# A change to a kernel

A Trainium2 kernel in Tile. Each change is traced through the code before it is run; then its result is given, and at the end why.

## The inputs

From the reference program:

~~~python
D_MODEL = 1024
BATCH = 1
SEQ = 1024
DEPTH = 1
DEC_BATCH = 1
DEC_SEQ = 256
PAST_LEN = 128
D_PLE = 256
D_CONV = D_MODEL // 2
D_RWKV = D_MODEL // 2
HEAD_SIZE = 64
N_HEADS = D_RWKV // HEAD_SIZE
LORA_W = 64
LORA_A = 64
LORA_G = 128
D_FF = 11 * D_MODEL // 4
NORM_EPS = 1e-6
GN_EPS = HEAD_SIZE * 1e-5
IN_SIZES = (D_CONV, D_CONV, D_CONV, D_RWKV, D_RWKV, D_RWKV,
            LORA_W + LORA_A, LORA_W + LORA_A, LORA_G, D_MODEL, D_MODEL)
IN_COLS = sum(IN_SIZES)
kernel_name = 'hybrid_bidir_conv_rwkv7_encoder'
_drawn_inputs = setup_inputs
def setup_inputs(seed: int = 0) -> dict:
    key = jax.random.key(seed)
    ks = iter(jax.random.split(key, 48))
    L = DEPTH
    def nrm(shape, scale):
        return scale * jax.random.normal(next(ks), shape, jnp.float32)
    def gain(shape):
        return 1.0 + nrm(shape, 0.05)
    return {
        'x_prompt': nrm((BATCH, SEQ, D_MODEL), 1.0),
        'x_sample': nrm((DEC_BATCH, DEC_SEQ, D_MODEL), 1.0),
        'p_prompt': nrm((DEPTH, BATCH, SEQ, D_PLE), 1.0),
        'p_sample': nrm((DEPTH, DEC_BATCH, DEC_SEQ, D_PLE), 1.0),
        'norm_mix_pre': gain((L, D_MODEL)),
        'norm_mix_post': gain((L, D_MODEL)),
        'norm_ffn_pre': gain((L, D_MODEL)),
        'norm_ffn_post': gain((L, D_MODEL)),
        'norm_ple_post': gain((L, D_MODEL)),
        'w_in': nrm((L, D_MODEL, IN_COLS), D_MODEL ** -0.5),
        'conv_w': nrm((L, 3, D_CONV), 3 ** -0.5),
        'conv_b': nrm((L, D_CONV), 0.02),
        'w_branch_a': nrm((L, D_CONV, D_MODEL), D_CONV ** -0.5),
        'shift_mu': jax.random.uniform(next(ks), (L, 2, LORA_W + LORA_A), jnp.float32, 0.2, 0.8),
        'decay_w0': -3.0 + nrm((L, 2, D_RWKV), 1.5),
        'decay_w2': nrm((L, 2, LORA_W, D_RWKV), 0.1),
        'iclr_a0': nrm((L, 2, D_RWKV), 0.5),
        'iclr_a2': nrm((L, 2, LORA_A, D_RWKV), LORA_A ** -0.5),
        'gate_g2': nrm((L, LORA_G, D_RWKV), LORA_G ** -0.5),
        'k_k': 0.85 + nrm((L, D_RWKV), 0.05),
        'k_a': 1.0 + nrm((L, D_RWKV), 0.05),
        'r_k': nrm((L, N_HEADS, HEAD_SIZE), 0.1),
        'gn_w': gain((L, D_RWKV)),
        'gn_b': nrm((L, D_RWKV), 0.02),
        'w_branch_b': nrm((L, D_RWKV, D_MODEL), D_RWKV ** -0.5),
        'w_out': nrm((L, D_MODEL, D_MODEL), D_MODEL ** -0.5),
        'w_up': nrm((L, D_MODEL, 2 * D_FF), D_MODEL ** -0.5),
        'ffn_conv_w': nrm((L, 3, 2 * D_FF), 3 ** -0.5),
        'ffn_conv_b': nrm((L, 2 * D_FF), 0.02),
        'w_down': nrm((L, D_FF, D_MODEL), D_FF ** -0.5),
        'w_ple': nrm((L, D_PLE, D_MODEL), D_PLE ** -0.5),
        'w_ple_gate': nrm((L, D_MODEL, D_MODEL), D_MODEL ** -0.5),
    }
def setup_inputs(seed=0):
    import zlib
    import numpy as np
    out = dict(_drawn_inputs(seed))
    spreads = {}
    factors = {'conv_b': 4.466,
     'decay_w2': 3.699,
     'k_k': 3.633,
     'k_a': 3.395,
     'gn_w': 3.322,
     'gn_b': 8.0,
     'ffn_conv_b': 3.845}
    for name, (base, spread) in spreads.items():
        noise = np.random.default_rng([zlib.crc32(name.encode()), seed]).standard_normal(out[name].shape)
        drawn = base * np.exp(spread * noise) if base else spread * noise
        out[name] = __import__('jax').numpy.asarray(drawn.astype(out[name].dtype))
    for name, factor in factors.items():
        out[name] = (out[name] * factor).astype(out[name].dtype)
    return out
~~~

## The kernel

This version passes the check below. Parts that the changes do not touch are left out, as marked.

~~~python
import numpy as np
import concourse.bass as bass
import concourse.tile as tile
from concourse import mybir
F32 = mybir.dt.float32
F32R = mybir.dt.float32r
AF = mybir.ActivationFunctionType
ALU = mybir.AluOpType
PSUM = bass.MemoryType.PSUM
DRAM = bass.MemoryType.DRAM
D = 1024
T = 1280
NT = 10
NCH = 20
DC = 512
FF = 2816
TTS = ((0, 512), (512, 512), (1024, 256))
SEQS = ((0, 1024), (1024, 256))
EXPC = float(np.exp(-0.5))
# ... lines 20 to 23 left out
C_MS = (256, 320)
C_IND = 384
C_EARLY = C_IND + 2
C_SCAN = C_EARLY
C_BO = C_SCAN + 1300
C_WI = C_BO + 128
C_N = C_WI + 256
def constants():
    c = np.zeros((128, C_N), np.float32)
    p = np.arange(128)
    c[:, C_ID:C_ID + 128] = np.eye(128)
    s = (p % 64)[:, None]
    t = np.arange(64)[None, :]
    c[:, C_MQ[0]:C_MQ[0] + 64] = s <= t
    c[:, C_MS[0]:C_MS[0] + 64] = s < t
    c[:, C_MQ[1]:C_MQ[1] + 64] = s >= t
    c[:, C_MS[1]:C_MS[1] + 64] = s > t
    c[:, C_SCAN:C_SCAN + 1300] = (np.arange(1300) % 65 != 0)[None, :]
    wi = np.zeros((128, 8, 32))
    for r in range(4):
        for cc in range(8):
            wi[r * 32:(r + 1) * 32, cc, 4 * cc + r] = 1
    c[:, C_WI:C_WI + 256] = wi.reshape(128, 256)
    c[:, C_BO:C_BO + 128] = p[:, None] // 64 == p[None, :] // 64
    c[:64, C_IND] = 1
    c[64:, C_IND + 1] = 1
    return c
class B:
    def __init__(self, tc, I, O):
        self.tc, self.nc, self.I, self.O = tc, tc.nc, I, O
# ... lines 54 to 62 stand in the diff
        K, M = src.shape
        kt = K // 128
        raw = self.sb(pool, [128, kt, M], F32, "raw", raws)
        lo = self.sb(pool, [128, kt, M], F32R, tag + "l", bufs)
        hi = self.sb(pool, [128, kt, M], F32R, tag + "h", bufs)
        (dma or nc.sync).dma_start(raw, src.rearrange("(k p) m -> p k m", p=128))
        self.split(raw, hi, lo, lo_eng)
        return hi, lo
    def mm3(self, out, nk, st, mv, start=True, stop=True):
        nc = self.nc
        for k in range(nk):
            sh, sl = st(k)
            mh, ml = mv(k)
            nc.tensor.matmul(out, sh, mh, start=start and k == 0, stop=False)
            nc.tensor.matmul(out, sh, ml, start=False, stop=False)
            nc.tensor.matmul(out, sl, mh, start=False, stop=stop and k == nk - 1)
    def rsqrt(self, pool, ms, n, tag):
        nc = self.nc
        s = self.sb(pool, [128, n], F32, tag + "s")
        nc.scalar.activation(s, ms, AF.Sqrt)
        return self.newton(pool, ms, s, n, tag, nc.vector)
    def newton(self, pool, ms, s, n, tag, V):
        r = self.sb(pool, [128, n], F32, tag + "r")
        V.reciprocal(r, s)
        q = self.sb(pool, [128, n], F32, tag + "q")
        V.tensor_tensor(q, r, r, ALU.mult)
        V.tensor_tensor(q, q, ms, ALU.mult)
        V.tensor_scalar(q, q, -0.5, 1.5, ALU.mult, ALU.add)
        o = self.sb(pool, [128, n], F32, tag + "o")
        V.tensor_tensor(o, r, q, ALU.mult)
        return o
    def rms(self, pool, x, junk, tag):
# ... lines 95 to 98 left out
        nc.vector.tensor_scalar(ms, ss, 1.0 / D, 1e-6, ALU.mult, ALU.add)
        return self.rsqrt(pool, ms, 1, tag)
def build(tc, I, O, dbg=None, upto=99):
    b = B(tc, I, O)
    nc = tc.nc
    sb = b.sb
    V, A, G, PE, SP = nc.vector, nc.scalar, nc.gpsimd, nc.tensor, nc.sync
    def tok(name, i, n=1):
        if i < 8:
            return I[name + "_prompt"][0, i * 128:(i + n) * 128, :]
        return I[name + "_sample"][0, (i - 8) * 128:(i - 8 + n) * 128, :]
# ... lines 110 to 112 left out
    def dump(name, ap):
        if dbg is not None and name in dbg:
            SP.dma_start(dbg[name], ap)
    open_pools = {}
    def pool(name, bufs=1, space=None, side=None):
        kw = {}
        if space is not None:
            kw["space"] = space
        if side is not None:
            kw["side"] = side
        cm = tc.tile_pool(name=name, bufs=bufs, **kw)
        p = cm.__enter__()
        open_pools[id(p)] = cm
        return p
    def close(*ps):
        for p in ps:
            open_pools.pop(id(p)).__exit__(None, None, None)
    dr = pool("dr", 1, DRAM)
    dram = lambda shape, tag: dr.tile(shape, F32, name=tag, tag=tag)
    d_in = [dram([DC, NT, 386], f"d_in{d}") for d in range(2)]
    d_kr = dram([DC, NT, 256], "d_kr")
    IN = dict(L=(0, 130), kd=(130, 258), nb=(258, 386), kk=(386, 514), r=(514, 642))
    d_v, d_g = dram([2, T, 256], "d_v"), dram([2, T, 256], "d_g")
    d_y = [dram([2, T, 256], f"d_y{d}") for d in range(2)]
    d_ob = dram([T, DC], "d_ob")
    d_yc = dram([DC, T], "d_yc")
    d_th = [dram([D, T], "d_thc"), dram([D, T], "d_thr")]
    d_x1 = dram([T, D], "d_x1")
    cp = pool("cp")
    cst = sb(cp, [128, C_EARLY], F32, "cst")
    ident = cst[:, C_ID:C_ID + 128]
    ind = cst[:, C_IND:C_IND + 2]
    bon = sb(cp, [128, NT, 8], F32, "bon")
    up = pool("up", side="left")
    U = sb(up, [128, 8, 2, T], F32R, "U")
    class Pin:
        def __init__(self, e):
            self.e = e
        def __getattr__(self, nm):
            f = getattr(self.e, nm)
            return lambda *a, **k: tc.keep_in_program_order(f(*a, **k))
    free = PE, V, A, G, SP
    PE, V, A, G, SP = (Pin(e) for e in free)
    pmm = pool("pmm", 2, PSUM)
    pt = pool("pt", 2, PSUM)
    psm = pool("psm", 1, PSUM)
    wp = pool("wp", 1, side="right")
    wq = pool("wq", 1, side="right")
    p1 = pool("p1", 1, side="right")
    PADS = (1, 513, 1027)
    SEQP = ((1, 1024), (1027, 256))
    ucm = lambda t0, n: (lambda k: (U[:, k, 0, t0:t0 + n], U[:, k, 1, t0:t0 + n]))
    def w_in(off, m=128):
        return I["w_in"][0, :, off:off + m]
    def mm3(out, st_, mv, k, last):
        (sh, sl), (mh, ml) = st_, mv
        PE.matmul(out, sh, mh, start=k == 0, stop=False)
        PE.matmul(out, sh, ml, start=False, stop=False)
        PE.matmul(out, sl, mh, start=False, stop=k == last)
    sides = []
    soon = []
    def side(fs):
        sides.extend(fs)
    def run_side(n=1000, qs=(soon, sides)):
        for q in qs:
            while q and n > 0:
                q.pop(0)()
                n -= 1
    class Block:
# ... lines 182 to 184 left out
        def load(self, _):
            self.raw = sb(wp, [128, 8, 128], F32, "raw", 2)
            SP.dma_start(self.raw, w_in(self.off).rearrange("(k p) m -> p k m", p=128))
        def split(self, _):
            self.w = sb(wp, [128, 8, 128], F32R, "wh", 2), sb(wp, [128, 8, 128], F32R, "wl", 2)
            A.copy(self.w[0], self.raw)
            yield
            V.tensor_tensor(self.w[1], self.raw, self.w[0].bitcast(F32), ALU.subtract)
        def units(self):
            hi, lo = self.w
            if self.begin:
                self.begin()
            for (t0, n), po in zip(TTS, PADS):
                ps = sb(pmm, [128, 512], F32, "mm")[:, 0:n]
                for k in range(8):
                    mm3(ps, (hi[:, k, :], lo[:, k, :]), ucm(t0, n)(k), k, 7)
                    yield n / 512 * 0.65
                self.evac(ps, t0, n, po)
            if self.done:
                self.done()
    class VBlock:
# ... lines 206 to 208 left out
        def load(self, kb):
            src = I["w_in"][0, :, OFF["v"]:OFF["v"] + DC].rearrange("(k p) (h q v) -> q k p h v", p=128, q=2, v=64)[self.par]
            raw = sb(wp, [128, 4, 256], F32, "raw", 2)
            for k in range(4):
                SP.dma_start(raw[:, k, :].rearrange("p (h v) -> p h v", v=64), src[kb * 4 + k])
            self.raw.append(raw)
        def split(self, kb):
            if kb == 0:
                hi, lo = sb(wp, [128, 4, 256], F32R, "wh", 2), sb(wp, [128, 4, 256], F32R, "wl", 2)
            elif self.par == 0:
                hi, lo = sb(wq, [128, 4, 256], F32R, "cvy"), sb(wq, [128, 4, 256], F32R, "cvp")
            else:
                hl = sb(wk, [128, 2, 4, 256], F32R, "ZL2")
                hi, lo = hl[:, 0], hl[:, 1]
            A.copy(hi, self.raw[kb])
            yield
            V.tensor_tensor(lo, self.raw[kb], hi.bitcast(F32), ALU.subtract)
            self.w.append((hi, lo))
        def units(self):
            for i2 in range(5):
                ps = sb(pmm, [128, 2, 256], F32, "mm")
                for j in range(2):
                    tk = slice((2 * i2 + j) * 128, (2 * i2 + j + 1) * 128)
                    for k in range(8):
                        hi, lo = self.w[k // 4]
                        mm3(ps[:, j, :], (U[:, k, 0, tk], U[:, k, 1, tk]), (hi[:, k % 4, :], lo[:, k % 4, :]), k, 7)
                        yield 0.33
                vt = sb(wq, [128, 2, 256], F32, "gth", 2)
                A.copy(vt, ps)
                SP.dma_start(d_v[self.par, i2 * 256:(i2 + 1) * 256, :].rearrange("(j p) m -> p j m", p=128), vt)
    class Fill:
        def __init__(self, items, left):
            self.items, self.at, self.cur, self.debt = items, 0, None, 0.0
            self.left = left
            self.q = [(x, p) for x in items for p in range(x.parts)]
# ... lines 244 to 250 left out
        def split_next(self):
            if self.ns < len(self.q):
                x, p = self.q[self.ns]
                yield from x.split(p)
                self.ns += 1
                self.load_next()
        def unit(self):
            if self.cur is None:
                self.cur = self.items[self.at].units()
                self.at += 1
                nxt = self.items[self.at].parts if self.at < len(self.items) else 0
                self.todo = [self.split_next() for _ in range(nxt)]
                self.n = 0
            t = next(self.cur, None)
            x = self.items[self.at - 1]
# ... lines 266 to 273 left out
            self.left -= t
            return t
        def prepare(self):
            if next(self.todo[0], self) is self:
                self.todo.pop(0)
# ... lines 279 to 282 left out
        def step(self):
            t = self.unit()
            if t is not None:
                self.debt -= t
                self.since += t
                if self.since > 0.6:
                    run_side(1)
                    self.since = 0.0
        def until(self, n):
            while self.at < n or (self.at == n and self.cur is not None):
                self.step()
            self.debt = 0.0
    zs, ks, kks, kns, S1 = {}, {}, {}, {}, {}
    def z_block(d):
        def begin():
            S1["z"] = sb(p1, [128, 1284], F32, "t5", 3)
            for c in (0, 1025, 1026, 1283):
                G.memset(S1["z"][:, c:c + 1], 0.0)
        def ev(ps, t0, n, po):
            A.copy(S1["z"][:, po:po + n], ps)
        def done():
            z = S1["z"]
            zl, zh = sb(p1, [128, T], F32R, f"zl{d}"), sb(p1, [128, T], F32R, f"zh{d}")
            z32 = sb(p1, [128, T], F32, "o5", 4)
            fs = []
            for (s0, n), (po, _) in zip(SEQS, SEQP):
                sh = po - 1 if d == 0 else po + 1
                fs += [lambda s0=s0, n=n, po=po, sh=sh: V.tensor_tensor(z32[:, s0:s0 + n], z[:, sh:sh + n], z[:, po:po + n], ALU.subtract),
                       lambda s0=s0, n=n, po=po: V.scalar_tensor_tensor(z32[:, s0:s0 + n], z32[:, s0:s0 + n], pc("shift_mu", d), z[:, po:po + n], ALU.mult, ALU.add)]
            fs += [lambda: A.activation(z32[0:64, :], z32[0:64, :], AF.Tanh),
                   lambda: A.copy(zh, z32),
                   lambda: V.tensor_tensor(zl, z32, zh.bitcast(F32), ALU.subtract)]
            side(fs)
            zs[d] = (zh, zl)
        return Block(OFF["zf" if d == 0 else "zb"], ev, begin, done)
    def gd_block():
        def begin():
            S1["g32"] = sb(p1, [128, T], F32, "t5", 3)
        def ev(ps, t0, n, po):
            A.activation(S1["g32"][:, t0:t0 + n], ps, AF.Tanh, scale=0.5)
        def done():
            g = S1["g32"]
            gh, gl = sb(p1b, [128, T], F32R, "k", 2), sb(p1b, [128, T], F32R, "gl")
            S1["g"] = gh, gl
            side([lambda: V.tensor_scalar(g, g, 0.5, 0.5, ALU.mult, ALU.add),
                  lambda: A.copy(gh, g),
                  lambda: V.tensor_tensor(gl, g, gh.bitcast(F32), ALU.subtract)])
        return Block(OFF["gd"], ev, begin, done)
    def g_out(i):
        gh, gl = S1["g"]
        tk = slice(i * 128, (i + 1) * 128)
        ps = sb(pt, [128, DC], F32, "tp")
        mm3(ps, (gh[:, tk], gl[:, tk]), S1["g2"], 0, 0)
        gt = sb(wq, [128, DC], F32, "gth", 2)
        A.copy(gt, ps)
        SP.dma_start(d_g[:, tk, :].rearrange("q t m -> t q m"), gt.rearrange("t (q m) -> t q m", q=2))
    def k_block(hp):
        def begin():
            ks[hp] = sb(p1b, [128, T], F32, "k", 2)
        def ev(ps, t0, n, po):
            A.copy(ks[hp][:, t0:t0 + n], ps)
        def done():
            kk = kks[hp] = sb(p1b, [128, T], F32, "kk", 1)
            sq = S1["sq"] = sb(p1, [128, T], F32, "t5", 3)
            side([lambda: V.tensor_scalar(kk, ks[hp], pc("k_k", hp), None, ALU.mult),
# ... lines 348 to 350 left out
    def kk_norm(hp):
        ps = sb(psm, [128, 3 * 512], F32, "sm")
        for t0, n in TTS:
            PE.matmul(ps[:, t0:t0 + n], cs1[:, 1300:1428], S1["sq"][:, t0:t0 + n], start=True, stop=True)
        n2 = kns[hp] = sb(p1, [128, T], F32, "t5", 3)
        V.tensor_scalar(n2, ps[:, 0:T], 1e-24, None, ALU.max)
        side([lambda t=t: V.reciprocal(n2[:, t:t + 320], n2[:, t:t + 320]) for t in range(0, T, 320)])
        side([lambda: V.tensor_tensor(n2, n2, kks[hp], ALU.mult)])
    def r_block(hp):
        def begin():
            S1["r"] = sb(p1, [128, T], F32, "o5", 4)
        def ev(ps, t0, n, po):
            A.copy(S1["r"][:, t0:t0 + n], ps)
        def done():
            x = S1["r"]
            rk = S1["rk"] = sb(p1, [128, T], F32, "t5", 3)
            side([lambda: to_in(0, "r", hp, x),
# ... lines 368 to 375 left out
    def lora(d, hp, which):
        hs, rows = slice(hp * 128, (hp + 1) * 128), slice(64 * which, 64 * which + 64)
        run_side()
        ps = sb(psm, [128, 3 * 512], F32, "sm")
        for t0, n in TTS:
            mm3(ps[:, t0:t0 + n], (lw[d][0][rows, hs], lw[d][1][rows, hs]), (zs[d][0][rows, t0:t0 + n], zs[d][1][rows, t0:t0 + n]), 0, 0)
        if which == 0:
            L = sb(p1, [128, NCH, 65], F32, "o5", 4)
            lo = 1 if d == 0 else 0
            z0 = 0 if d == 0 else 64
            G.memset(L[:, :, z0:z0 + 1], 0.0)
            A.activation(L[:, :, lo:lo + 64], ps[:, 0:T].rearrange("p (c t) -> p c t", t=64), AF.Tanh,
                         bias=half[:, 4 * d + hp:4 * d + hp + 1], scale=0.5)
# ... lines 389 to 431 left out
    items = [z_block(0), z_block(1), gd_block()]
# ... lines 433 to 439 left out
    left = sum(x.us for x in items)
    first_branch = len(items)
    TAIL = 15.0
    MG, U2, xss = [], [], {}
    br = {}
    class Branch:
# ... lines 446 to 449 left out
            self.raw = sb(wp, [128, 4, 128], F32, "raw", 2)
            SP.dma_start(self.raw, I[("w_branch_a", "w_branch_b")[self.which]][0, :, self.j * 128:(self.j + 1) * 128].rearrange("(k p) m -> p k m", p=128))
        def split(self, _):
            self.w = sb(wp, [128, 4, 128], F32R, "wh", 2), sb(wp, [128, 4, 128], F32R, "wl", 2)
            A.copy(self.w[0], self.raw)
            yield
            V.tensor_tensor(self.w[1], self.raw, self.w[0].bitcast(F32), ALU.subtract)
# ... lines 457 to 466 left out
                ps = sb(pmm, [128, 512], F32, "mm")[:, 0:n]
# ... lines 468 to 485 left out
    class Out:
# ... lines 487 to 490 left out
            raw = sb(wp, [128, 2, 512], F32, "raw", 2)
            SP.dma_start(raw, I["w_out"][0, p * 256:p * 256 + 256, self.h * 512:self.h * 512 + 512].rearrange("(k p) m -> p k m", p=128))
            self.raw.append(raw)
        def split(self, p):
            if p % 2 == 0:
                tg = ("yc", "ob")[self.h] + str(p // 2)
                br["wo", self.h, p // 2] = sb(ab, [128, 4, 512], F32R, tg + "h"), sb(ab, [128, 4, 512], F32R, tg + "l")
            hi, lo = (t[:, 2 * (p % 2):2 * (p % 2) + 2, :] for t in br["wo", self.h, p // 2])
            A.copy(hi, self.raw[p])
            yield
            V.tensor_tensor(lo, self.raw[p], hi.bitcast(F32), ALU.subtract)
# ... lines 502 to 510 left out
    def half_out(i, h):
        q = min(i // 4, 2)
        tk = slice(i * 128 - TTS[q][0], (i + 1) * 128 - TTS[q][0])
        hs = slice(h * 512, (h + 1) * 512)
        ps = sb(pm4, [128, 512], F32, "m", 6)
        for k in range(8):
            hi, lo = br["wo", h, k // 4]
# ... lines 518 to 527 left out
    def x1(i):
# ... lines 529 to 552 left out
    def to_u2(i):
        while ("x1", i) not in br:
            run_side(1)
        q = min(i // 4, 2)
        if q == len(U2):
            U2.append(sb(gp, [128, 8, 2, TTS[q][1]], F32R, f"MG{q}"))
        tk = slice(i * 128 - TTS[q][0], (i + 1) * 128 - TTS[q][0])
        for j in range(2):
            ps = sb(pmm, [128, 4, 128], F32, "mm")
            for k in range(4):
                PE.transpose(ps[:, k, :], xss[i][:, (4 * j + k) * 128:(4 * j + k + 1) * 128], ident)
                yield 0.11
            uh = U2[q][:, 4 * j:4 * j + 4, 0, tk]
            A.copy(uh, ps)
            V.tensor_tensor(U2[q][:, 4 * j:4 * j + 4, 1, tk], ps, uh.bitcast(F32), ALU.subtract)
# ... lines 568 to 577 left out
    fill = Fill(items, left)
# ... lines 579 to 592 left out
        A.activation(xs, X0[i], AF.Square, accum_out=ss)
# ... lines 594 to 597 left out
    def scale(i):
# ... lines 599 to 619 left out
        raw = sb(p0, [128, DC], F32, "sm", 2)
# ... lines 621 to 627 left out
    for i in range(NT):
# ... lines 629 to 631 left out
        pss = []
# ... lines 633 to 641 left out
        for j, (ps, uh) in enumerate(pss):
# ... lines 643 to 653 left out
        if i in (7, 8, 9):
            name, raw = smalls[i - 7]
            hi, lo = sb(p1, [128, DC], F32R, name + "h"), sb(p1, [128, DC], F32R, name + "l")
# ... lines 657 to 694 left out
    wg = pool("wg", 1, side="right")
# ... lines 696 to 700 left out
    MT = [sb(wk, [128, 8, 64], F32, f"MT{i}") for i in range(2)]
# ... lines 702 to 721 left out
    def a_prep(n):
# ... lines 723 to 725 left out
        S = st[n]
# ... lines 727 to 730 left out
        K = S["K"] = sb(wk, [128, 8, 128], F32, "K", 1)
        L = LS[n % 3]
# ... lines 733 to 736 left out
        fs = [lambda: A.activation(u4(Pi), ld["L"][:, :, :, inc], AF.Exp, scale=EXPC / 2),
# ... lines 738 to 746 left out
    def a_gram(n, par, h):
        d, g = steps[n]
        S = st[n]
# ... lines 750 to 753 left out
        ps = sb(pg, [128, 4, 128], F32, "g")
# ... lines 755 to 768 left out
        ps = sb(pg, [128, 8, 64], F32, "g")
# ... lines 770 to 776 left out
    def b_inv(n):
        d, g = steps[n]
        S = st[n]
        Ut = S["U"]
        W = S["W"] = sb(wk, [128, 8, 32], F32, "W", 2)
# ... lines 782 to 796 left out
    def b_back(n):
        d, g = steps[n]
        S = st[n]
        Mt, W = MT[n % 2], S["W"]
        c1, c2, r1, r2 = quads(d)
        dW = dr.tile([32, 32, 32], F32, name="dW", tag="dW", bufs=2)
        for r in range(4):
            SP.dma_start(dW.rearrange("u (c r) j -> r u c j", r=4)[r], W[r * 32:(r + 1) * 32])
# ... lines 805 to 811 left out
    def b_d(n):
        d, g = steps[n]
        c1, c2, r1, r2 = quads(d)
        Dm = st[n]["D"] = sb(wk, [128, 8, 32], F32, "Dm", 1)
        for par in range(2):
            V.transpose(Dm[r1[par]], MT[n % 2][r1[par], :, c1])
    def b_x2(n):
        d, g = steps[n]
        S = st[n]
        c1, c2, r1, r2 = quads(d)
        ps = sb(pa, [128, 8, 32], F32, "x")
        X2 = S["X2"] = sb(wk, [128, 8, 32], F32, "X2", 1)
        for par in range(2):
            for u in range(8):
                PE.matmul(ps[r2[par], u, :], S["AT"][r1[par], u, c2], S["D"][r1[par], u, :], start=True, stop=True)
        for par in range(2):
            A.copy(X2[r2[par]], ps[r2[par]])
    def b_m21(n):
# ... lines 830 to 832 left out
        ps = sb(pa, [128, 8, 32], F32, "x")
        for par in range(2):
            for u in range(8):
                PE.matmul(ps[r1[par], u, :], S["X2"][r2[par], u, :], Mt[r2[par], u, c2], start=True, stop=True)
        for par in range(2):
            A.copy(Mt[r1[par], :, c2], ps[r1[par]])
    def chunks(n):
        return (0, 1) if steps[n][0] == 0 else (1, 0)
    def c_p1(n, ci):
        S, c = st[n], chunks(n)[ci]
        SV, L = S["SV"], LS[n % 3]
# ... lines 844 to 847 left out
        for par in range(2):
            rw, co = halves[par], par * 64
            for hp in range(4):
                PE.matmul(ps1[rw, hp, :], L[:, par, 2 * hp + c, :], SV[:, c, par, hp, :], start=True, stop=True)
        R = S["R"] = sb(wk, [128, 4, 64], F32, "R", 1)
        A.copy(R[0:64], ps1[0:64])
        V.tensor_copy(R[64:128], ps1[64:128])
        psy = S["psy"] = sb(pa, [128, 4, 64], F32, "y")
        for par in range(2):
            rw, ow, qo = halves[par], halves[1 - par], (1 - par) * 64
            for hp in range(4):
                PE.matmul(psy[ow, hp, :], L[rw, 2, 2 * hp + c, :], SV[rw, c, par, hp, :], start=hp == 0, stop=False, skip_group_check=True)
        Sc = S["Sc"] = sb(wk, [128, 4, 64], F32, "Sc", 2)
        for par in range(2):
            A.copy(Sc[halves[par]], SV[halves[par], c, par])
    def c_sa(n, ci):
# ... lines 864 to 866 left out
        for par in range(2):
            rw = halves[par]
            for hp in range(4):
                PE.matmul(ps2[rw, hp, :], Mt[rw, 2 * hp + c, :], S["R"][rw, hp, :], start=True, stop=True)
        A.copy(SV[0:64, c, 0], ps2[0:64])
        V.tensor_copy(SV[64:128, c, 1], ps2[64:128])
    def c_z(n, ci):
# ... lines 874 to 878 left out
        if not (ci == 1 and n in (7, 9, 17, 19)):
            ps3 = sb(pa, [128, 4, 64], F32, "p3")
            nSV, nc_ = (SV, order[1]) if ci == 0 else (st[n + 1]["SV"], chunks(n + 1)[0])
            for par in range(2):
                rw, co = halves[par], par * 64
                for hp in range(4):
                    PE.matmul(ps3[rw, hp, :], Zl[:, par, 2 * hp + c, co:co + 64], SV[:, c, par, hp, :], start=True, stop=True)
            V.tensor_tensor(Sc, ps3, Sc, ALU.add)
# ... lines 887 to 889 left out
        for par in range(2):
            ow, qo = halves[1 - par], (1 - par) * 64
            for hp in range(4):
                PE.matmul(psy[ow, hp, :], Zl[:, par, 2 * hp + c, qo:qo + 64], SV[:, c, par, hp, :], start=False, stop=hp == 3, skip_group_check=True)
        if ci == 0:
            S["Y"] = sb(wk, [128, 2, 4, 64], F32, "Y", 1)
        A.copy(S["Y"][:, c], psy)
# ... lines 897 to 899 left out
    gnw, gnb = sb(wg, [128, DC], F32, "gnw"), sb(wg, [128, DC], F32, "gnb")
    for t, nm in ((gnw, "gn_w"), (gnb, "gn_b")):
        for par in range(2):
            SP.dma_start(t[:, par * 256:(par + 1) * 256].rearrange("p (h v) -> p h v", v=64),
                         I[nm][0].rearrange("(h p v) -> p h v", p=2, v=64)[par].unsqueeze(0).broadcast_to((128, 4, 64)))
    def gn_load(g):
        tk = slice(g * 128, (g + 1) * 128)
        ya, yb = sb(wq, [128, 2, DC], F32, "cvp"), sb(wq, [128, 2, DC], F32, "cvy")
        t4 = ya[:, 0], ya[:, 1], yb[:, 0], yb[:, 1]
        for t, src in zip(t4, (d_y[0], d_y[1], d_v, d_g)):
            SP.dma_start(t.rearrange("t (q m) -> t q m", q=2), src[:, tk, :].rearrange("q t m -> t q m"))
        return t4
    def group_norm(g, t4):
        tk = slice(g * 128, (g + 1) * 128)
# ... lines 914 to 916 left out
        V.tensor_tensor(y, y, y2, ALU.add)
        yield
        mean = sb(wg, [128, 8], F32, "gm", 2)
        V.tensor_reduce(mean, h8(y), mybir.AxisListType.X, ALU.add)
        V.tensor_scalar(mean, mean, 1.0 / 64, None, ALU.mult)
        yield
        V.tensor_tensor(h8(y), h8(y), bc(mean), ALU.subtract)
        A.activation(y2, y, AF.Square)
        yield
        yield
        var = sb(wg, [128, 8], F32, "gv", 2)
        V.tensor_reduce(var, h8(y2), mybir.AxisListType.X, ALU.add)
        V.tensor_scalar(var, var, 1.0 / 64, 64e-5, ALU.mult, ALU.add)
        s = sb(wg, [128, 8], F32, "grs")
        A.activation(s, var, AF.Sqrt)
        V.tensor_tensor(h8(v), h8(v), bc(bon[:, g, :]), ALU.mult)
        yield
        rs = b.newton(wg, var, s, 8, "gr", V)
        yield
        V.tensor_tensor(h8(y), h8(y), bc(rs), ALU.mult)
        yield
        V.tensor_tensor(y, y, gnw, ALU.mult)
        yield
        V.tensor_tensor(y, y, gnb, ALU.add)
        yield
        V.tensor_tensor(y, y, v, ALU.add)
        yield
        pq = lambda t: t.rearrange("t (p h v) -> t p h v", p=2, v=64)
        V.tensor_tensor(y2.rearrange("t (h p v) -> t p h v", p=2, v=64), pq(y), pq(q), ALU.mult)
        SP.dma_start(d_ob[tk, :], y2)
    load_x(0)
    go(18.0)
    side(a_prep(0))
    run_side()
# ... lines 951 to 960 left out
    side(a_prep(1))
    go(11.0)
    run_side()
# ... lines 964 to 974 left out
    side(a_prep(2))
# ... lines 976 to 980 left out
    fill.until(13)
# ... lines 982 to 985 left out
    def gap(us, g=0):
        k = max(1, round(us / 0.8))
        for _ in range(k):
            fill.run(us * share / k)
            if g:
                next(gn, None)
    for n in range(N):
        share = max(0.0, fill.left - TAIL) / (N - n) / 18.6
# ... lines 994 to 1000 left out
        run_side()
# ... lines 1002 to 1026 left out
        side(a_prep(n + 3))
# ... lines 1028 to 1034 left out
        for _ in gn:
            pass
# ... lines 1037 to 1039 left out
    close(wk, pa, pg)
    pt = pool("pt3", 2, PSUM)
    ab = pool("ab", 1, side="right")
    pair = lambda nm, n: (sb(ab, [128, 4, n], F32R, nm + "h"), sb(ab, [128, 4, n], F32R, nm + "l"))
    br[0] = [pair(f"yc{q}", n) for q, (t0, n) in enumerate(TTS)]
    br[1] = [pair(f"ob{q}", n) for q, (t0, n) in enumerate(TTS)]
    def stage_yc(i):
        yc = sb(ab, [128, T], F32, "aj", 3)
        SP.dma_start(yc, d_yc[i * 128:(i + 1) * 128, :])
        fs = []
        for q, (t0, n) in enumerate(TTS):
            fs += [lambda q=q, t0=t0, n=n: A.copy(br[0][q][0][:, i, :], yc[:, t0:t0 + n]),
                   lambda q=q, t0=t0, n=n: V.tensor_tensor(br[0][q][1][:, i, :], yc[:, t0:t0 + n], br[0][q][0][:, i, :].bitcast(F32), ALU.subtract)]
        return fs
    def rest(gen):
        return [lambda: next(gen, None) for _ in range(12)]
    ycs = [stage_yc(i) for i in range(3)]
    go(4.0)
    side(ycs[0] + [lambda: ycs.append(stage_yc(3))] + ycs[1] + [lambda: load_ob(0, 2)] + ycs[2] + [lambda: load_ob(2, 2)])
    side(rest(group_norm(gl_g, gl_t)) + [lambda: load_ob(4, 4), lambda: side(ycs[3])])
    obs = {}
    def load_ob(i, n):
        while n > 0:
            if i < 4 or i == 6:
                o = sb(ab, [128, T], F32, "aj", 3) if i < 4 else sb(wq, [128, T], F32, "cvp")
                w, ts = 2, (o[:, 0:512], o[:, 512:1024])
            else:
                w, ts = 1, (sb(wq, [128, DC], F32, "gth", 2) if i > 7 else sb(wg, [128, DC], F32, ("gnw", "gnb")[i % 2]),)
            for j, t in enumerate(ts):
# ... lines 1069 to 1071 left out
    def stage_ob(i):
        q = min(i // 4, 2)
        tk = slice(i * 128 - TTS[q][0], (i + 1) * 128 - TTS[q][0])
        ps = sb(pt, [128, 4, 128], F32, "tp")
        for k in range(4):
            PE.transpose(ps[:, k, :], obs[i][:, k * 128:(k + 1) * 128], ident)
        hi, lo = (t[:, :, tk] for t in br[1][q])
        A.copy(hi, ps)
        V.tensor_tensor(lo, ps, hi.bitcast(F32), ALU.subtract)
    fill.until(first_branch)
    run_side()
    close(up)
    gp = pool("gp", 1, side="left")
    fcol = sb(gp, [128, 176], F32, "fcol")
    MG += [sb(gp, [128, 8, 2, n], F32R, f"MG{q}") for q, (t0, n) in enumerate(TTS)]
    br["i", 0, 0].gate()
    load_ob(8, 2)
    br["i", 1, 0].gate()
    go(1.5)
    for i in range(NT):
        stage_ob(i)
        if i == 1:
            br["i", 0, 1].gate()
        if i == 3:
            br["i", 0, 2].gate()
        if i == 7:
            br["i", 1, 1].gate()
        go(0.9)
    fill.until(first_out - 4)
    gpost, gffn = sb(ab, [128, D], F32, "yc2h"), sb(ab, [128, D], F32, "yc2l")
    fill.until(first_out - 1)
    SP.dma_start(gpost, I["norm_mix_post"].broadcast_to((128, D)))
    SP.dma_start(gffn, I["norm_ffn_pre"].broadcast_to((128, D)))
# ... lines 1105 to 1213 stand in the diff
            m["p"] = sb(wp, [128, 256], F32, "raw", 2)
            SP.dma_start(m["p"], I["p_prompt"][0, 0, toks(i), :] if i < 8 else I["p_sample"][0, 0, toks(i - 8), :])
            m["x"] = sb(p5, [128, D], F32, "h", 3)
            SP.dma_start(m["x"], d_x1[toks(i), :])
    def squares(i, nm, x):
        ss = M[i][nm] = sb(fp, [128, 1], F32, nm + "ss", 2)
        A.activation(sb(p5, [128, D], F32, "raw"), x, AF.Square, accum_out=ss)
    def root(i, nm, eps):
        ms, s = sb(fp, [128, 1], F32, nm + "ms", 2), sb(fp, [128, 1], F32, nm + "s", 2)
        V.tensor_scalar(ms, M[i][nm], 1.0 / D, eps, ALU.mult, ALU.add)
        A.activation(s, ms, AF.Sqrt)
        M[i][nm] = ms, s
    def to_x2(i):
        x2, rs = f[:, i, :], b.newton(fp, *M[i]["n3"], 1, "n3", V)
        V.scalar_tensor_tensor(x2, x2, rs, gf, ALU.mult, ALU.mult)
        V.tensor_tensor(x2, x2, M[i]["x"], ALU.add)
    def transposed(src, nk, dst):
        for j in range(0, nk, 4):
            n = min(4, nk - j)
            ps = sb(pm, [128, 4, 128], F32, "tp", 2)[:, 0:n]
            for k in range(n):
                PE.transpose(ps[:, k, :], src[:, (j + k) * 128:(j + k + 1) * 128], ident)
            A.copy(dst[:, j:j + n, 0, :], ps)
# ... lines 1237 to 1245 stand in the diff
        for h in range(2):
# ... lines 1247 to 1252 stand in the diff
            hs = slice(h * 512, (h + 1) * 512)
            ps = sb(pm, [128, 512], F32, f"p{h}")
            prod(ps, 2, lambda k: (pT[:, k, 0, :], pT[:, k, 1, :]), lambda k: (wpe[:, 0, k, hs], wpe[:, 1, k, hs]))
            V.scalar_tensor_tensor(t[:, hs], t[:, hs], 1.0, ps, ALU.add, ALU.mult)
    def finish(i):
        t, rs = M[i]["t"], b.newton(fp, *M[i]["n4"], 1, "n4", V)
# ... lines 1259 to 1287 stand in the diff
        if i > 0:
            squares(i - 1, "n4", M[i - 1]["t"])
            root(i - 1, "n4", 4e-6)
        if i + 1 < NT:
# ... lines 1292 to 1298 stand in the diff
        if i + 1 < NT:
# ... lines 1300 to 1306 stand in the diff
        'w_branch_a', 'shift_mu', 'decay_w0', 'decay_w2', 'iclr_a0', 'iclr_a2', 'gate_g2',
        'k_k', 'k_a', 'r_k', 'gn_w', 'gn_b', 'w_branch_b', 'w_out', 'w_up', 'ffn_conv_w',
        'ffn_conv_b', 'w_down', 'w_ple', 'w_ple_gate']
_OUTS = [('y_prompt', (1, 1024, 1024)), ('y_sample', (1, 256, 1024))]
def kernel(**inputs):
    import concourse.bacc as bacc
    from concourse.bass_utils import run_bass_kernel_spmd
    nc = bacc.Bacc("TRN2", target_bir_lowering=False, num_devices=1, dynamic_dma_scratch_size=SCRATCH)
    arrays, I, O = {}, {}, {}
    for name in _INS:
        a = np.ascontiguousarray(inputs[name])
        arrays[f"in_{name}"] = a
        I[name] = nc.dram_tensor(f"in_{name}", a.shape, mybir.dt.from_np(a.dtype), kind="ExternalInput").ap()
    c = constants()
    arrays["in_consts"] = c
    I["consts"] = nc.dram_tensor("in_consts", c.shape, F32, kind="ExternalInput").ap()
    for name, shape in _OUTS:
        O[name] = nc.dram_tensor(f"out_{name}", shape, F32, kind="ExternalOutput").ap()
    with tile.TileContext(nc) as tc:
        build(tc, I, O)
    r = run_bass_kernel_spmd(nc, [arrays], core_ids=[0])
    return tuple(r.results[0][f"out_{name}"] for name, _ in _OUTS)
~~~

## The check

Each version is built for the chip and then run in the instruction-level simulator with its race detector on. The run must end, and the outputs must be finite and agree with the reference within bounds. A version can fail by a data race, a semaphore race, a deadlock, NaN or inf, wrong values, a read of memory that it has not written, or a refusal by the build. The simulator fills memory that was never written with NaN and refuses most reads of bytes that still belong to an earlier tile. Tile gives a tile its slot at its first write; tiles of one tag take their slots in the order in which the code first writes them, while other ready work may be reordered; a deadlock over slots is found when the kernel is built.

## Change 1, to the kernel above

~~~diff
--- before.py
+++ after.py
@@ -54,9 +54,9 @@
     def sb(self, pool, shape, dt=F32, tag=None, bufs=None):
         kw = {} if bufs is None else dict(bufs=bufs)
         return pool.tile(shape, dt, name=tag, tag=tag, **kw)
-    def split(self, x, hi, lo, lo_eng=None):
+    def split(self, x, hi, lo, lo_eng=None, hi_eng=None):
         nc = self.nc
-        nc.scalar.copy(hi, x)
+        (hi_eng or nc.scalar).copy(hi, x)
         (lo_eng or nc.vector).tensor_tensor(lo, x, hi.bitcast(F32), ALU.subtract)
     def weight(self, pool, src, tag, bufs, lo_eng=None, raws=2, dma=None):
         nc = self.nc
@@ -1105,109 +1105,169 @@
     fill.until(first_out)
     close(pt)
     pm4 = pool("pm4", 6, PSUM)
-    for _ in range(3):
-        sb(pm4, [128, 512], F32, "m", 6)
     for i in range(2):
         load_res(i)
     br["junk"] = sb(wp, [128, D], F32, "wh", 2)
-    fill.until(len(items))
-    run_side()
-    for i in (8, 9):
-        for _ in to_u2(i):
-            pass
-    PE, V, A, G, SP = free
-    dump("x1", d_x1)
-    close(ab, wg, wq, pm4)
-    pm5 = pool("pm5", 2, PSUM)
-    pm, pd = pm5, pmm
-    fp = pool("fp", 1, side="left")
-    p5 = pool("p5", 1, side="right")
+    fill.until(len(items) - 4)
+    NK, NB = FF // 128, 2 * FF // 128
+    NG = NK // 2
+    W, H, acts, wds = {}, {}, {}, {}
+    cbs = [kb + v * NK for kb in range(NK) for v in range(2)]
+    def load_up(n):
+        if n < NB:
+            W[n] = sb(wp, [128, 8, 128], F32, "raw", 2)
+            SP.dma_start(W[n], I["w_up"][0, :, cbs[n] * 128:cbs[n] * 128 + 128].rearrange("(k p) m -> p k m", p=128))
+    def split_up(n):
+        if n < NB:
+            raw = W[n]
+            hi, lo = W[n] = sb(wp, [128, 8, 128], F32R, "wh", 2), sb(wp, [128, 8, 128], F32R, "wl", 2)
+            b.split(raw, hi, lo, G, A)
+    def up_block(n):
+        hi, lo = W.pop(n)
+        ps = sb(pm5, [128, 3 * 512], F32, "mm")
+        for q, (t0, m) in enumerate(TTS):
+            for k in range(8):
+                yield q
+                mm3(ps[:, t0:t0 + m], (hi[:, k, :], lo[:, k, :]), (U2[q][:, k, 0, :], U2[q][:, k, 1, :]), k, 7)
+        H[n] = ps
+    def convolved(n):
+        cb, ps = cbs[n], H[n]
+        h = H[n] = sb(p5, [128, T], F32, "h", 3)
+        def tap(s0, m, w):
+            o, i = (slice(s0 + 1, s0 + m), slice(s0, s0 + m - 1)) if w == 0 else (slice(s0, s0 + m - 1), slice(s0 + 1, s0 + m))
+            V.scalar_tensor_tensor(h[:, o], ps[:, i], fcol[:, 44 * w + cb:44 * w + cb + 1], h[:, o], ALU.mult, ALU.add)
+        fs = [lambda: A.activation(h, ps[:, 0:T], AF.Identity, scale=fcol[:, 44 + cb:45 + cb], bias=fcol[:, 132 + cb:133 + cb])]
+        for s0, m in SEQS:
+            fs += [lambda s0=s0, m=m: tap(s0, m, 0), lambda s0=s0, m=m: tap(s0, m, 2)]
+        if n % 2 == 0:
+            fs.append(lambda: A.activation(h, h, AF.Gelu_apprx_tanh))
+        else:
+            hg = H.pop(n - 1)
+            ac = acts[n // 2] = sb(fp, [128, 2, T], F32R, "act", 4)
+            fs += [lambda: V.tensor_tensor(hg, hg, h, ALU.mult), lambda: A.copy(ac[:, 0, :], hg),
+                   lambda: V.tensor_tensor(ac[:, 1, :], hg, ac[:, 0, :].bitcast(F32), ALU.subtract)]
+        return fs
+    def load_down(kb):
+        wds[kb] = sb(p5, [128, D], F32, "raw")
+        SP.dma_start(wds[kb], I["w_down"][0, kb * 128:(kb + 1) * 128, :])
+    def split_down(kb, pw, tags):
+        raw = wds[kb]
+        lo, hi = sb(pw, [128, D], F32R, tags[0], 2), sb(pw, [128, D], F32R, tags[1], 2)
+        b.split(raw, hi, lo, G, A)
+        wds[kb] = hi, lo
+    def prod(out, nk, st_, mv):
+        for k in range(nk):
+            mm3(out, st_(k), mv(k), k, nk - 1)
+    def down(g, i):
+        tk, pss = slice(i * 128, (i + 1) * 128), []
+        for h in range(2):
+            hs = slice(h * 512, (h + 1) * 512)
+            ps = sb(pmm, [128, 512], F32, "mm")
+            a, w = [acts[2 * g + k] for k in range(2)], [wds[2 * g + k] for k in range(2)]
+            prod(ps, 2, lambda k: (a[k][:, 0, tk], a[k][:, 1, tk]), lambda k: (w[k][0][:, hs], w[k][1][:, hs]))
+            pss.append(ps)
+            if g + 1 < NG:
+                add_down(g, i, h, ps)
+                run_side(1)
+        return pss
+    def add_down(g, i, h, ps):
+        hs = slice(h * 512, (h + 1) * 512)
+        if g == 0:
+            A.copy(f[:, i, hs], ps)
+        else:
+            V.tensor_tensor(f[:, i, hs], f[:, i, hs], ps, ALU.add)
     fr = sb(wp, [128, 2, 128], F32, "raw", 2)
     fw = I["ffn_conv_w"][0].rearrange("a (r p) -> (a r) p", p=128)
     SP.dma_start(fr[:, 0, :], fw[0:128])
     SP.dma_start(fr[0:4, 1, :], fw[128:132])
     SP.dma_start(fr[4:48, 1, :], I["ffn_conv_b"][0].rearrange("(r p) -> r p", p=128))
-    ps = sb(pd, [128, 512], F32, "mm")
+    load_up(0)
+    fill.until(len(items) - 2)
+    ps = sb(pmm, [128, 512], F32, "mm")
     PE.transpose(ps[:, 0:128], fr[:, 0, :], ident)
     PE.transpose(ps[:, 128:176], fr[0:48, 1, :], ident[0:48, 0:48])
     V.tensor_copy(fcol, ps[:, 0:176])
+    load_up(1)
+    split_up(0)
+    fill.until(len(items))
+    close(pm4)
+    pm5 = pool("pm5", 2, PSUM)
+    late = [8, 9]
+    qs = 0
+    for q in up_block(0):
+        if q != qs:
+            qs = q
+            for _ in to_u2(late.pop(0)):
+                pass
+        run_side(1)
+    run_side()
+    dump("x1", d_x1)
+    close(ab, wg, wq)
+    fp = pool("fp", 1, side="left")
+    p5 = pool("p5", 1, side="right")
     f = sb(fp, [128, NT, D], F32, "f")
-    NK = FF // 128
-    def up_block(cb):
-        hi, lo = b.weight(wp, I["w_up"][0, :, cb * 128:(cb + 1) * 128], "w", 2, G)
-        ps = sb(pm, [128, 3 * 512], F32, "mm")
-        for q, (t0, n) in enumerate(TTS):
-            b.mm3(ps[:, t0:t0 + n], 8, lambda k: (hi[:, k, :], lo[:, k, :]),
-                  lambda k: (U2[q][:, k, 0, :], U2[q][:, k, 1, :]))
-        h = sb(p5, [128, T], F32, "h", 3)
-        A.activation(h, ps[:, 0:T], AF.Identity, scale=fcol[:, 44 + cb:45 + cb], bias=fcol[:, 132 + cb:133 + cb])
-        for s0, n in SEQS:
-            V.scalar_tensor_tensor(h[:, s0 + 1:s0 + n], ps[:, s0:s0 + n - 1], fcol[:, cb:cb + 1], h[:, s0 + 1:s0 + n], ALU.mult, ALU.add)
-            V.scalar_tensor_tensor(h[:, s0:s0 + n - 1], ps[:, s0 + 1:s0 + n], fcol[:, 88 + cb:89 + cb], h[:, s0:s0 + n - 1], ALU.mult, ALU.add)
-        return h
-    def up(g):
-        acts = []
-        for kb in (2 * g, 2 * g + 1):
-            hg = up_block(kb)
-            A.activation(hg, hg, AF.Gelu_apprx_tanh)
-            hv = up_block(NK + kb)
-            ac = sb(fp, [128, 2, T], F32R, "act", 4)
-            V.tensor_tensor(hg, hg, hv, ALU.mult)
-            b.split(hg, ac[:, 0, :], ac[:, 1, :])
-            acts.append(ac)
-        return acts
-    def w_down(g, tags, pw):
-        wds = []
-        for kb in (2 * g, 2 * g + 1):
-            lo, hi = sb(pw, [128, D], F32R, tags[0], 2), sb(pw, [128, D], F32R, tags[1], 2)
-            raw = sb(p5, [128, D], F32, "raw")
-            SP.dma_start(raw, I["w_down"][0, kb * 128:(kb + 1) * 128, :])
-            b.split(raw, hi, lo, G)
-            wds.append((hi, lo))
-        return wds
-    def down(g, i, acts, wds):
-        tk = slice(i * 128, (i + 1) * 128)
-        for h in range(2):
-            hs = slice(h * 512, (h + 1) * 512)
-            ps = sb(pd, [128, 512], F32, "mm")
-            b.mm3(ps, 2, lambda k: (acts[k][:, 0, tk], acts[k][:, 1, tk]), lambda k: (wds[k][0][:, hs], wds[k][1][:, hs]))
-            if g == 0:
-                A.copy(f[:, i, hs], ps)
-            else:
-                V.tensor_tensor(f[:, i, hs], f[:, i, hs], ps, ALU.add)
-    NG = NK // 2
-    acts = {0: up(0)}
-    for g in range(NG):
-        if g + 1 < NG:
-            wds = w_down(g, ("wdl", "wdh"), p5)
-            acts[g + 1] = up(g + 1)
-            for i in range(NT):
-                down(g, i, acts[g], wds)
-    close(pm)
-    wds = w_down(NG - 1, ("wl", "wh"), wp)
+    split_up(1)
+    load_up(2)
+    run_side(1000, [convolved(0)])
+    for n in range(1, NB):
+        g, j = n // 4 - 1, n % 4
+        load_up(n + 2)
+        split_up(n + 1)
+        if g >= 0:
+            if j in (1, 2):
+                split_down(2 * g + j - 1, p5, ("wdl", "wdh"))
+            if j in (0, 1):
+                load_down(2 * g + j)
+        for _ in up_block(n):
+            pass
+        if j < 3:
+            run_side(1000, [convolved(n)])
+        else:
+            side(convolved(n))
+            if g < 0:
+                run_side()
+            elif n < NB - 1:
+                for i in range(NT):
+                    down(g, i)
+    close(pm5)
     pm = pool("pm6", 1, PSUM)
-    WG = []
+    WG = [sb(gp, [128, 8, 2, 512], F32R, f"MG{h}") for h in range(2)]
+    wpe = sb(gp, [128, 2, 2, D], F32R, "MG2")
+    stage = []
     for h in range(2):
-        w = sb(gp, [128, 8, 2, 512], F32R, f"MG{h}")
         for k in range(0, 8, 2):
-            raw = sb(wp, [128, D], F32, "raw", 2).rearrange("p (k m) -> p k m", k=2)
-            SP.dma_start(raw, I["w_ple_gate"][0, k * 128:(k + 2) * 128, h * 512:(h + 1) * 512].rearrange("(k p) m -> p k m", p=128))
-            b.split(raw, w[:, k:k + 2, 0, :], w[:, k:k + 2, 1, :], G)
-        WG.append(w)
-    wpe = sb(gp, [128, 2, 2, D], F32R, "MG2")
+            stage.append((I["w_ple_gate"][0, k * 128:(k + 2) * 128, h * 512:(h + 1) * 512].rearrange("(k p) m -> p k m", p=128),
+                          WG[h][:, k:k + 2, 0, :], WG[h][:, k:k + 2, 1, :]))
     for k in range(2):
-        raw = sb(wp, [128, D], F32, "raw", 2)
-        SP.dma_start(raw, I["w_ple"][0, k * 128:(k + 1) * 128, :])
-        b.split(raw, wpe[:, 0, k, :], wpe[:, 1, k, :], G)
+        stage.append((I["w_ple"][0, k * 128:(k + 1) * 128, :], wpe[:, 0, k, :], wpe[:, 1, k, :]))
+    raws = []
+    def load_wg():
+        if len(raws) < len(stage):
+            raw = sb(wp, [128, D], F32, "raw", 2)
+            raws.append(raw.rearrange("p (k m) -> p k m", k=2) if len(raws) < 8 else raw)
+            SP.dma_start(raws[-1], stage[len(raws) - 1][0])
+    def split_wg(j):
+        b.split(raws[j], stage[j][1], stage[j][2], G, A)
+        load_wg()
+    load_down(NK - 2)
+    load_wg()
+    load_wg()
+    for i in range(NT):
+        down(NG - 2, i)
+        if i == 0:
+            split_down(NK - 2, wp, ("wl", "wh"))
+            load_down(NK - 1)
+        elif i == 2:
+            split_down(NK - 1, wp, ("wl", "wh"))
+        if i > 0:
+            split_wg(i - 1)
+    run_side()
+    split_wg(NT - 1)
     gf, gl = sb(p5, [128, D], F32, "wdh", 2), sb(p5, [128, D], F32, "wdh", 2)
     SP.dma_start(gf, I["norm_ffn_post"].broadcast_to((128, D)))
     SP.dma_start(gl, I["norm_ple_post"].broadcast_to((128, D)))
-    PE, V, A, G, SP = (Pin(e) for e in free)
     M = {}
     toks = lambda i: slice(i * 128, (i + 1) * 128)
-    def prod(out, nk, st_, mv):
-        for k in range(nk):
-            mm3(out, st_(k), mv(k), k, nk - 1)
     def p6_load(i):
         if i < NT:
             m = M[i] = {}
@@ -1237,9 +1297,11 @@
             V.tensor_tensor(dst[:, j:j + n, 1, :], ps, dst[:, j:j + n, 0, :].bitcast(F32), ALU.subtract)
     def turn(i):
         xT = M[i]["xT"] = sb(fp, [128, 8, 2, 128], F32R, "act", 4)
-        pT = M[i]["pT"] = sb(p5, [128, 2, 2, 128], F32R, "wdl", 2)
         transposed(f[:, i, :], 8, xT)
-        transposed(M[i]["p"], 2, pT)
+    def turn_p(i):
+        if i < NT:
+            pT = M[i]["pT"] = sb(p5, [128, 2, 2, 128], F32R, "wdl", 2)
+            transposed(M[i]["p"], 2, pT)
     def gated(i):
         xT = M[i]["xT"]
         t = M[i]["t"] = sb(p5, [128, D], F32, "h", 3)
@@ -1247,6 +1309,8 @@
             ps = sb(pm, [128, 512], F32, f"g{h}")
             prod(ps, 8, lambda k: (xT[:, k, 0, :], xT[:, k, 1, :]), lambda k: (WG[h][:, k, 0, :], WG[h][:, k, 1, :]))
             A.activation(t[:, h * 512:(h + 1) * 512], ps, AF.Tanh, scale=0.5)
+            if h == 0:
+                turn_p(i + 1)
     def embedded(i):
         pT, t = M[i]["pT"], M[i]["t"]
         for h in range(2):
@@ -1259,29 +1323,22 @@
         V.scalar_tensor_tensor(t, t, rs, gl, ALU.mult, ALU.mult)
         V.tensor_tensor(t, t, f[:, i, :], ALU.add)
         SP.dma_start(O["y_prompt"][0, toks(i), :] if i < 8 else O["y_sample"][0, toks(i - 8), :], t)
-    def last_down(i):
-        tk, pss = toks(i), []
-        for h in range(2):
-            ps = sb(pd, [128, 512], F32, "mm")
-            prod(ps, 2, lambda k: (acts[NG - 1][k][:, 0, tk], acts[NG - 1][k][:, 1, tk]),
-                 lambda k: (wds[k][0][:, h * 512:(h + 1) * 512], wds[k][1][:, h * 512:(h + 1) * 512]))
-            pss.append(ps)
-        return pss
-    def add_down(i, pss):
+    def last_adds(i, pss):
         for h, ps in enumerate(pss):
-            hs = slice(h * 512, (h + 1) * 512)
-            V.tensor_tensor(f[:, i, hs], f[:, i, hs], ps, ALU.add)
+            add_down(NG - 1, i, h, ps)
     p6_load(0)
-    for i in range(2):
-        add_down(i, last_down(i))
+    p6_load(1)
+    for i in range(3):
+        last_adds(i, down(NG - 1, i))
         if i == 0:
             squares(0, "n3", f[:, 0, :])
             root(0, "n3", 1e-6)
+        if i == 1:
             to_x2(0)
-            p6_load(1)
+    turn_p(0)
     turn(0)
     for i in range(NT + 1):
-        pss = last_down(i + 2) if i + 2 < NT else []
+        pss = down(NG - 1, i + 3) if i + 3 < NT else []
         if i + 1 < NT:
             squares(i + 1, "n3", f[:, i + 1, :])
             root(i + 1, "n3", 1e-6)
@@ -1292,7 +1349,7 @@
             to_x2(i + 1)
         if i > 0:
             finish(i - 1)
-        add_down(i + 2, pss)
+        last_adds(i + 3, pss)
         p6_load(i + 2)
         if i < NT:
             gated(i)
@@ -1300,7 +1357,7 @@
             turn(i + 1)
         if i < NT:
             embedded(i)
-    close(p5, wp, fp, gp, pm, pd, cp, dr)
+    close(p5, wp, fp, gp, pm, pmm, cp, dr)
 SCRATCH = 1024
 _INS = ['x_prompt', 'x_sample', 'p_prompt', 'p_sample', 'norm_mix_pre', 'norm_mix_post',
         'norm_ffn_pre', 'norm_ffn_post', 'norm_ple_post', 'w_in', 'conv_w', 'conv_b',
~~~

### Trace

**Step 1. The diff in order.**
- `split` gains `hi_eng`.
- The three unwritten `pm4` tiles go. `fill` is stopped at `len(items) - 4`, then `- 2`, then at the end, and the FFN functions move up.
- `fr`, `load_up(0)`, `load_up(1)` and `split_up(0)` use `wp` tags `raw`, `wh`, `wl`. `fcol` is made from a `pmm` bank.
- `close(pm4)` and `pm5` come before `up_block(0)`, which is interleaved with `to_u2(8)` and `to_u2(9)`.
- The FFN loop is flattened over 44 blocks and pinned. `close(pm5)` comes before the last `convolved` runs.
- `WG`/`wpe` are staged during `down(NG - 2, i)`.
- In the last phase `down` runs three ahead, and `turn_p` is split from `turn`.

**Step 2. `split` operands.** `(hi_eng or nc.scalar).copy(hi, x)` receives a `Pin`, which is truthy. Its `copy` is ScalarE, and `lo` is a GpSimd `tensor_tensor` on SBUF tiles only. The Trainium skill bars GpSimd from PSUM; `raw`, `hi` and `lo` are all SBUF. Legal.

**Step 3. PSUM banks.** `pmm` has 2 banks and `pm4` 6. `pm5` has 2 x [128,1536] fp32, 3 banks each, so 6. `pm6` has `tp` x2, `g0`, `g1`, `p0`, `p1`, so 6. Every phase sums to 8. Matmul pieces at 0, 512 and 1024 stay inside one bank.

**Step 4. `raw` in `wp`, two slots.** First writes: `fr`, W0, W1, W2. W1 takes the slot of `fr`, whose last readers are the two transposes, issued before `load_up(1)`. W2 takes W0's slot after `split_up(0)`. At loop n, `load_up(n + 2)` takes W[n]'s slot, split one trip earlier. At n=42, `load_up(44)` does nothing. Whether an `Out` part still needs `raw` after `fr` depends on item lists left out.

**Step 5. `wh`, two slots, with `br["junk"]` holding one.** Could `split_up(1)` starve? Order is junk, wh0, wh1. wh1 needs junk's last use, inside `x1(9)`. `to_u2(9)` loops `while ("x1", i) not in br: run_side(1)`, and `run_side()` follows, both before `split_up(1)`. Later wh[n+1] takes wh[n-1]'s slot, whose matmuls are already issued. No cycle.

**Step 6. `U2` inside `up_block(0)`.** `yield q` precedes each `mm3`. At q=0 there are eight yields on U2[0]. The first q=1 yield runs `to_u2(8)`, which finds `q == len(U2)` (2) and creates U2[2]. The first q=2 yield runs `to_u2(9)`. Only then is `U2[2]` read, with columns 0..255 written. U2[1] covers tokens 4..7; its writer sits in left-out item code, finished by `fill.until(len(items))`, as the old code required also. `late` is popped twice, for two changes of q.

**Step 7. `close(pm4)` before the sides are drained.** Formerly `run_side()` came first. Can a pending side still read a `pm4` tile while `up_block(0)` writes those banks? The bodies after `half_out`'s k loop and of `x1` are left out. Tile's release of a tile depends on all its accessors, so a late reader delays the new tile's first write rather than racing it. A cycle would need an `x1(9)` reader of `pm4` placed on A or V behind `to_u2(8)`'s evacuation, while that evacuation waits on PE transposes behind the blocked matmul. Eight `run_side(1)` calls, plus those that `to_u2(8)` forces, come before that evacuation. The printed lines show no such reader; this remains the main doubt.

**Step 8. `fcol`.** Written by `V.tensor_copy(fcol, ps[:, 0:176])` before `convolved(0)`. `fr[0:4,1]` and `fr[4:48,1]` are both written before the 48-row transpose. Taps use columns `cb`, `44+cb`, `88+cb`, `132+cb`, the same columns as before.

**Step 9. `convolved` and `act`.** `cbs` = 0, 22, 1, 23, and so on. Even n is gate, odd n value, and `H.pop(n - 1)` is the activated gate, whose list ran first. `H[n] = ps` is set only when the generator ends, and every caller exhausts it. `act` has 4 slots: acts 0,1 from n=1,3 and acts 2,3 from n=5,7. acts[4] at n=9 takes the slot freed by `down(0, ·)` at n=7. The eight queued closures of `convolved(7)` run in the twenty `run_side(1)` calls of `down`.

**Step 10. `wds`.** For g=0: n=4 load 0; n=5 split 0, load 1; n=6 split 1; n=7 use. The single `p5` `raw` is always split before the next load. Middle trip g=5: n=24, 25, 26, used at 27. For g=9: n=40..42 fill 18 and 19; n=43 skips `down`, which runs after the loop as `down(NG - 2, i)`. All groups 0..10 occur once; `g == 0` copies, the others add.

**Step 11. `close(pm5)` with `convolved(43)` queued.** Its first closure and its taps read that `ps` after the close. The `pm6` tiles are first written in `turn_p(0)`, after `run_side()`, so the readers precede them in code and release ordering covers the overlap. acts[21] is complete before `down(10, ·)`.

**Step 12. Gate weights.** `WG` reuses MG0/MG1 after `up_block(43)`'s matmuls. `stage` has 10 entries: two preloads, then one per `split_wg`, stopping at 10. i=1..9 split 0..8, and `split_wg(NT - 1)` splits 9. `wl`/`wh` for blocks 20 and 21 take slots freed by blocks 42 and 43. `gf`, `gl` take both `wdh` slots after `down(9, ·)` is done.

**Step 13. Last phase.** `pss` holds both `pmm` banks from `down(10, i+3)` to `last_adds(i+3)`; no PSUM tile is used between. f[0..2] are summed before the loop, so `squares(i + 1)` always sees finished rows. pT has 2 slots: `turn_p(2)` in `gated(1)` needs pT0, consumed by `embedded(0)`. xT2 takes xT0's slot, free after `gated(0)`, while acts 20 and 21 hold two. `h` with three: x0, x1, x2, then t0 in x0's slot after `to_x2(0)`; x3 takes x1's; t1 takes x2's after `to_x2(2)`. `turn_p(10)` is guarded. `finish(9)` happens at i=10.

**Step 14. Names.** `pd` has no printed use left. `pm` is assigned once and read later by closures; `f`, `fp`, `p5` exist before `convolved(0)` runs, since `close(ab, wg, wq)` and the two pools precede it.

**Step 15. Forecast.** No printed line yields a fault. The riskiest new access is `up_block(0)`'s first write to `pm5` over `pm4` banks with sides pending. It should be held by the release that depends on all accessors; a slot deadlock there is the chief alternative. A pass is expected.

Verdict before the run: it passes the check (chance of passing: 66 in 100).

### Result

The version passed the check.

## Why change 1 passed

A near version read memory that it had not written, or went out of bounds:

~~~text
RuntimeError: Attempt to read data for sbuf tensor MG2_14214 (id: 1634) accessed memory that's potentially conflicting with
  - MG2_12196 (line 56, 
~~~

From that version to this one:

~~~diff
--- before.py
+++ after.py
@@ -1128,6 +1128,6 @@
         for q, (t0, m) in enumerate(TTS):
             for k in range(8):
+                yield q
                 mm3(ps[:, t0:t0 + m], (hi[:, k, :], lo[:, k, :]), (U2[q][:, k, 0, :], U2[q][:, k, 1, :]), k, 7)
-                yield q
         H[n] = ps
     def convolved(n):
~~~

The riskiest point is `up_block(0)`, which reads `U2` while the last two token blocks are still being transposed into it. The driving loop calls `to_u2(late.pop(0))` when the yielded `q` changes. With `yield q` ahead of `mm3`, the first `q` of 1 runs `to_u2(8)`, which creates `U2[2]` and fills columns 0 to 127. The first `q` of 2 runs `to_u2(9)`, which fills 128 to 255. Only then does the first `mm3` on `U2[2]` read its 256 columns.

The near version yields after `mm3`. There `to_u2(8)` ran after the first `q` = 1 product, so the tile existed, but the first `q` = 2 product was issued before `to_u2(9)`. Columns 128 to 255 of `U2[2]`, tag `MG2`, then still belonged to the earlier `MG2` tile. The message matches: a read of `MG2_14214` conflicts with `MG2_12196`. It does not print the columns or the instruction, so that product is the likely reader.

The deciding rule is the checker's refusal of bytes that belong to an earlier tile. Pinned instructions keep program order and dependencies follow the code, so a write coded after a read cannot supply that read.

The trace in hindsight. The forecast was right. Step 6 decided it: it ran the yields by hand and placed `to_u2(9)` before the first `U2[2]` read, which is what the near version lacks. The recounts of 8 calls ahead of `to_u2(8)`, 8 closures against 20 calls, and 10 `stage` entries agree with the code.

Left-out lines carried part of step 4 (`Out` parts), step 5 (the use of junk inside `x1(9)`), step 6 (the `U2[1]` writer) and step 7 (`pm4` readers). The pass settles step 7's doubt: closing `pm4` before the sides drain gives no slot deadlock. It settles nothing about the chip.

To carry over. When a generator's yields trigger the producers of what it reads, check whether each yield stands before or after the first read of each new piece, and whether every producer of that tile, not only the one that creates it, has run.
